# A change to a kernel

A Trainium2 kernel in raw Bass. Each change is traced through the code before it is run; then its result is given, and at the end why.

## The inputs

From the reference program:

~~~python
D_MODEL = 1024
BATCH = 1
SEQ = 1024
DEPTH = 2
DEC_BATCH = 8
DEC_SEQ = 1
PAST_LEN = 256
PAGE_SIZE = 128
HA = 4
DA = 128
WA = HA * DA
HB = 4
DKB = 64
DVB = 64
WB = HB * DVB
DC = 256
CONV_W = 31
D_FF = 2816
FFN_CONV_W = 3
Q_BLOCK = 128
RET_CHUNK = 128
ROPE_BASE = 10000.0
EPS = 1e-6
COL_SIZES = (WA, WA, WA, HA, HB * DKB, HB * DKB, WB, WB, DC, DC)
N_IN = sum(COL_SIZES)
kernel_name = 'hybrid_fox_retnet_conformer_decoder_step'
F32 = jnp.float32
_drawn_inputs = setup_inputs
def setup_inputs(seed: int = 0) -> dict:
    key = jax.random.key(seed)
    ks = jax.random.split(key, 32)
    n_pages = PAST_LEN // PAGE_SIZE
    n_used = DEC_BATCH * n_pages
    n_pool = n_used + (n_used + 3) // 4
    perm = jax.random.permutation(ks[0], n_pool)
    page_table = perm[:n_used].reshape(DEC_BATCH, n_pages).astype(jnp.int32)
    def nrm(k, shape, s):
        return jax.random.normal(k, shape, F32) * s
    return {
        'x_prompt': nrm(ks[1], (BATCH, SEQ, D_MODEL), 1.0),
        'x_sample': nrm(ks[2], (DEC_BATCH, DEC_SEQ, D_MODEL), 1.0),
        'cache_k': nrm(ks[3], (DEPTH, n_pool, PAGE_SIZE, HA, DA), 1.0),
        'cache_v': nrm(ks[4], (DEPTH, n_pool, PAGE_SIZE, HA, DA), 1.0),
        'cache_logf': jax.nn.log_sigmoid(4.0 + nrm(ks[5], (DEPTH, n_pool, PAGE_SIZE, HA), 1.0)),
        'state_ret': nrm(ks[6], (DEPTH, DEC_BATCH, HB, DKB, DVB), 0.5),
        'state_conv': nrm(ks[7], (DEPTH, DEC_BATCH, CONV_W - 1, DC), 1.0),
        'state_ffn_conv': nrm(ks[8], (DEPTH, DEC_BATCH, FFN_CONV_W - 1, 2 * D_FF), 1.0),
        'page_table': page_table,
        'c_prompt': nrm(ks[9], (BATCH, D_MODEL), 1.0),
        'c_sample': nrm(ks[10], (DEC_BATCH, D_MODEL), 1.0),
        'ada_w': nrm(ks[11], (DEPTH, D_MODEL, 6 * D_MODEL), 0.5 * D_MODEL ** -0.5),
        'ada_b': nrm(ks[12], (DEPTH, 6 * D_MODEL), 0.02),
        'norms': 1.0 + nrm(ks[13], (DEPTH, 4, D_MODEL), 0.1),
        'w_in': nrm(ks[14], (DEPTH, D_MODEL, N_IN), D_MODEL ** -0.5),
        'b_f': 4.0 + nrm(ks[15], (DEPTH, HA), 0.5),
        'ret_gn_g': 1.0 + nrm(ks[16], (DEPTH, WB), 0.1),
        'conv_w': nrm(ks[17], (DEPTH, CONV_W, DC), CONV_W ** -0.5),
        'conv_b': nrm(ks[18], (DEPTH, DC), 0.02),
        'conv_ln_g': 1.0 + nrm(ks[19], (DEPTH, DC), 0.1),
        'conv_ln_b': nrm(ks[20], (DEPTH, DC), 0.02),
        'w_o': nrm(ks[21], (DEPTH, D_MODEL, D_MODEL), D_MODEL ** -0.5),
        'ffn_up': nrm(ks[22], (DEPTH, D_MODEL, 2 * D_FF), D_MODEL ** -0.5),
        'ffn_conv_w': nrm(ks[23], (DEPTH, FFN_CONV_W, 2 * D_FF), FFN_CONV_W ** -0.5),
        'ffn_conv_b': nrm(ks[24], (DEPTH, 2 * D_FF), 0.02),
        'ffn_down': nrm(ks[25], (DEPTH, D_FF, D_MODEL), D_FF ** -0.5),
    }
def setup_inputs(seed=0):
    import zlib
    import numpy as np
    out = dict(_drawn_inputs(seed))
    spreads = {}
    factors = {'cache_logf': 3.351, 'conv_b': 4.886, 'conv_ln_b': 8.0, 'ffn_conv_b': 5.34}
    for name, (base, spread) in spreads.items():
        noise = np.random.default_rng([zlib.crc32(name.encode()), seed]).standard_normal(out[name].shape)
        drawn = base * np.exp(spread * noise) if base else spread * noise
        out[name] = __import__('jax').numpy.asarray(drawn.astype(out[name].dtype))
    for name, factor in factors.items():
        out[name] = (out[name] * factor).astype(out[name].dtype)
    return out
~~~

## The kernel

This version passes the check below. Parts that the changes do not touch are left out, as marked.

~~~python
from contextlib import ExitStack
import numpy as np
import concourse.bass as bass
from concourse import mybir
F32 = mybir.dt.float32
F32R = mybir.dt.float32r
BF16 = mybir.dt.bfloat16
I32 = mybir.dt.int32
ALU = mybir.AluOpType
ACT = mybir.ActivationFunctionType
AX_X = mybir.AxisListType.X
P = 128
D_MODEL, TP, S, DEPTH = 1024, 1024, 8, 2
NT = TP + S
KD = D_MODEL // P
HA, DA, HB, DB, DC = 4, 128, 4, 64, 256
# ... lines 17 to 19 left out
FT = D_FF // P
PAST, PAGE = 256, 128
NPG = PAST // PAGE
EPS = 1e-6
NC8 = TP // P
TC = NC8 + 1
# ... lines 26 to 29 left out
A_SCALE = DA ** -0.5
# ... lines 31 to 35 left out
HALVES = ((0, 512), (512, 1024))
# ... lines 37 to 47 left out
        at, n = CONST[name]
# ... lines 49 to 67 left out
    half = DB // 2
# ... lines 69 to 82 left out
        self.e, self.sem, self.n = e, sem, 0
# ... lines 84 to 105 left out
    last = None
# ... lines 107 to 120 left out
def const(k, name):
    at, n = CONST[name]
    return k.consts[:, at:at + n]
def bc(ap, axis, n):
    shape = list(ap.shape)
    shape.insert(axis, n)
    return ap.unsqueeze(axis).to_broadcast(shape)
def block_entry(k):
    nc, d = k.nc, k.dram
    with ExitStack() as ctx:
        sb = lambda n, s, t=F32: ctx.enter_context(nc.sbuf_tensor(k.tag + n, s, t))
        ps = lambda n, s, t=F32: ctx.enter_context(nc.psum_tensor(k.tag + n, s, t))
        sem = lambda n: ctx.enter_context(nc.semaphore(n))
# ... lines 134 to 138 left out
        loaded, const_loaded, turned, moved, csilu, cturned, zeroed = (
# ... lines 140 to 157 left out
            dve.tensor_copy(k.ident_bf[:, :], const(k, "ident"))
# ... lines 159 to 173 left out
        def _(pe):
            ident = const(k, "ident")
# ... lines 176 to 194 left out
V_ADA, V_NORM, V_CB, V_LG, V_LB, V_GN = 0, 48, 80, 82, 84, 86
def block_modulation(k, L):
# ... lines 197 to 201 left out
    with ExitStack() as ctx:
        sb = lambda n, s, t=F32: ctx.enter_context(nc.sbuf_tensor(k.tag + n, s, t))
# ... lines 204 to 207 left out
        sq = [sb(f"msq{i}", [P, NT]) for i in range(3)]
# ... lines 209 to 215 left out
        (product_done, row_ready, turned, added, c_ready, rows_loaded, rows_turned, scaled, summed, sums_ready, link_v) = (
            k.sem(n) for n in ("product_done", "row_ready", "turned", "added", "c_ready", "rows_loaded", "rows_turned", "scaled",
                               "summed", "sums_ready", "link_v"))
# ... lines 219 to 222 left out
        row = lambda a: a.rearrange("(r p) -> r p", p=P)
# ... lines 224 to 238 left out
        def _(pe):
            def turn(b):
# ... lines 241 to 322 left out
        last = pe.matmul(st[0:w, c:c + 1], tile[:, c * P:c * P + w], const(k, "ones")[:, 0:1],
                         start=(first and c == 0), stop=final, skip_group_check=True)
# ... lines 325 to 333 left out
    return dve.tensor_tensor(diag[:, :, :], bc(const(k, "ident"), 1, TC), bc(k.inv[:, :], 2, P), ALU.mult)
# ... lines 335 to 337 left out
        last = pe.matmul(rb[:, OFF + a:OFF + b], const(k, "ones"), flat[:, a:b], start=True, stop=True)
    return last
POOL_LOWS = (0, 2, 4, 6)
class Normed:
# ... lines 342 to 360 left out
    def on_act(self, act):
# ... lines 362 to 364 left out
        for kk in range(KD):
            act.wait_ge(self.h_scaled, kk + 1)
            ht, hi, bias = self.h[kk % 3], k.h_hi[:, kk, 0:TP], k.mod[:, self.shift, kk, 0:1]
# ... lines 368 to 403 left out
def block_project(k, L):
    nc, d = k.nc, k.dram
    tiles = [COL_CA + DC, COL_CA, COL_CA + DC + P, COL_CA + P] + [COL_BQ + P * j for j in range(6)]
    with ExitStack() as ctx:
        sb = lambda n, s, t=F32: ctx.enter_context(nc.sbuf_tensor(k.tag + n, s, t))
# ... lines 409 to 422 left out
        normed = Normed(k, slot[0], [u[:, 0, 0:TP], u[:, 1, 0:TP], swap[:, 0:TP]], hs, 0, 1)
        diag_ready, rb_ready = k.sem("diag_ready"), k.sem("rb_ready")
# ... lines 425 to 500 left out
        def _(pe):
            ident = const(k, "ident")
# ... lines 503 to 560 left out
        def _(act):
# ... lines 562 to 569 left out
            for i in range(nt):
# ... lines 571 to 597 left out
                elif 4 <= i < 8:
# ... lines 599 to 605 left out
                    for quad in range(4):
                        src = 32 * (quad ^ 1)
# ... lines 608 to 615 left out
        def _(dve):
# ... lines 617 to 666 left out
            for part, row, plus in ((2, 1, 0.0), (4, 2, 1.0), (5, 3, 0.0)):
                mod_gain(k, dve, part, row, plus).then_inc(k.quiet, 1)
PASS = ((0, 344), (344, 688), (688, NT))
NORM_COLS = ((0, 384), (384, 768), (768, NT))
N_TILES = 3 * HA + 2
N_PASS = 3 * N_TILES
ROW_AT = (0, 1, 0, 3, 0, 0, 0, 0)
ST = 400
def block_mixer(k, L):
    nc, d = k.nc, k.dram
    with ExitStack() as ctx:
        sb = lambda n, s, t=F32: ctx.enter_context(nc.sbuf_tensor(k.tag + n, s, t))
        ps = lambda n, s: ctx.enter_context(nc.psum_tensor(k.tag + n, s, F32))
        arena = k.x[:, :, :].rearrange("p a b -> p (a b)")
        q, kf = ([arena[:, NT * (2 * n + i):NT * (2 * n + i) + NT] for i in range(2)] for n in range(2))
        vf, bias = arena[:, 4 * NT:5 * NT], arena[:, 5 * NT:5 * NT + TP]
# ... lines 683 to 698 stand in the diff
        gv, gy, gt = (sb(n, [P, TC * (HB + 1)]) for n in ("gv", "gy", "gt"))
        dense = [ps(f"dense{i}", [P, BANK]) for i in range(2)]
# ... lines 701 to 709 stand in the diff
             "state_loaded", "turned", "scored", "kz_done", "kv_moved", "att_done", "qxi_done", "ready", "up_ready",
             "state_done", "moved", "pre_link", "cum_ready", "qk_ready", "vst_ready", "samp_ready", "samp_link", "samp_read",
# ... lines 712 to 718 stand in the diff
        N_POOL = d["cache_k"].shape[1]
        (lf_loaded, e_ready, b_ready, lg_ready, qk_ready2, rows_ready, rows_link, neg_ready, exp_done, prob_ready, pt_ready) = (
            k.sem("p_" + n) for n in ("lf_loaded", "e_ready", "b_ready", "lg_ready", "qk_ready", "rows_ready", "rows_link", "neg_ready",
                                      "exp_done", "prob_ready", "pt_ready"))
        R = S * HA
# ... lines 724 to 730 stand in the diff
        LAST = N_PASS + 4
        def column(n):
            if n >= 3 * HA:
                return COL_BQ + P * (6 + n - 3 * HA)
            return (2 * HA * DA, 0, HA * DA)[n % 3] + DA * (n // 3)
        def phase(p):
            h, at = divmod(p - 9, 9)
            return (h, at) if p >= 9 and h < HA else (HA, p - 9 - 9 * HA) if p >= 9 else (-1, at)
# ... lines 739 to 743 left out
        def _(sp):
            def load(n):
                if n >= 3:
                    sp.wait_ge(lo_done, n - 2)
                src = w_in[:, :, column(n):column(n) + P] if n < N_TILES else w_o[:, :, P * (n - N_TILES):P * (n - N_TILES) + P]
# ... lines 749 to 751 left out
            def load_keys(h):
                if h == 0:
                    sp.wait_ge(tapped, 2 * CONV_W - TAPS_EARLY)
                elif h < 3:
                    sp.wait_ge(prod_done, 2 * h)
                else:
                    sp.wait_ge(scored, NC8 * 3)
                    sp.wait_ge(turned, 9)
                    sp.wait_ge(new_done, 9)
                for n in range(S * NPG):
                    sp.dma_start(pages[h][:, n % NPG, DA * (n // NPG):DA * (n // NPG) + DA],
                                 d["cache_k"][L, bass.ds(page(n), 1), :, h, :].rearrange("o p n -> p (o n)")).then_inc(k_loaded[h % 2], 16)
            def store(h):
                sp.wait_ge(tok_moved, 3 * h + 3)
                for name, src in (("k_prompt", k_tok), ("v_prompt", v_tok[h % 2])):
# ... lines 767 to 773 stand in the diff
                    "s h d e -> (h d) s e")).then_inc(state_loaded, 16)
            load(2)
# ... lines 776 to 812 left out
        def _(pe):
            ident, ones, pair = (const(k, n) for n in ("ident", "ones", "pair"))
# ... lines 815 to 863 left out
            def back(c):
                b = c % 2
                pe.wait_ge(kv_moved, c + 1)
                pe.wait_ge(att_done, c + 1)
                pe.wait_ge(qxi_done, c + 1)
                pe.wait_ge(state_done, c + 1)
                if c == 0:
                    pe.wait_ge(samp_read, 2)
                    pe.wait_ge(cum_read, 1)
                else:
                    pe.wait_ge(r_moved, c)
                for hh in range(2):
                    for hp in range(2):
                        pe.matmul(o_bank[64 * hp:64 * hp + 64, P * hh:P * hh + P], vt[b][:, P * hh + 64 * hp:P * hh + 64 * hp + 64],
# ... lines 878 to 883 left out
                for hh in range(2):
                    for hp in range(2):
                        cols = slice(P * hh + 64 * hp, P * hh + 64 * hp + 64)
                        last = pe.matmul(x_bank[64 * hp:64 * hp + 64, 64 * hh:64 * hh + 64], kz[b][:, cols], vt[b][:, cols],
                                         start=True, stop=True)
                last.then_inc(up_ready, 1)
            def turn_blocks(src):
# ... lines 891 to 905 stand in the diff
                else:
                    pe.wait_ge(p_moved, NC8 * h)
                pe.wait_ge(evac, 9 * h + 3)
                turn_blocks(vf)
            def turn_keys(h):
                pe.wait_ge(tok_moved, 3 * h + 1)
                pe.wait_ge(evac, 9 * h + 9)
                turn_blocks(kf[h % 2])
                if h == 0:
# ... lines 915 to 926 stand in the diff
                pe.matmul(sc[:, a0 + n - P:a0 + n], k.ident_bf[:, :], k.mask_bf[:, :], start=True, stop=False, skip_group_check=True)
                for a, b in HALVES:
                    if a < n:
                        last = pe.matmul(sc[:, a0 + a:a0 + min(b, n)], q[h % 2][:, P * i:P * i + P], kf[h % 2][:, a:min(b, n)],
                                         start=(b < n), stop=True, skip_group_check=True)
                last.then_inc(scored, 1)
            def turn_probs(h, i):
                pe.wait_ge(normed, NC8 * h + i + 1)
                if i < 2:
                    pe.wait_ge(tok_moved, 3 * h + 2)
                else:
                    pe.wait_ge(p_moved, NC8 * h + (i - 1 if i < 4 else i))
                for c in range(i + 1):
                    to = score_cols(i)[0] + P * c
                    last = pe.transpose(turn[:, to:to + P], prob[i % 2][:, P * c:P * c + P], ident)
                last.then_inc(p_turned, 1)
            def values(h, i):
# ... lines 944 to 956 stand in the diff
                    row = P * (ROW_AT[i] + c)
                    last = pe.matmul(o_bank[:, at:at + P], v_tok[h % 2][:, P * c:P * c + P], prob_t[:, row:row + P],
                                     start=(c == 0), stop=(c == i))
                last.then_inc(o_ready, 1)
            def attention(h, at):
                if at == 0:
# ... lines 963 to 969 stand in the diff
                elif at == 1:
                    scores(h, 0)
                    scores(h, 1)
                    turn_keys(h)
                elif at == 2:
# ... lines 975 to 991 left out
                elif at == 6:
                    values(h, 4)
                    turn_probs(h, 5)
                    scores(h, 7)
# ... lines 996 to 1017 stand in the diff
                if n == 0:
                    pe.wait_ge(state_done, 1 + NC8)
# ... lines 1020 to 1044 left out
            def norm_rows(n):
                pe.wait_ge(g_diag, n + 1)
                a, b = NORM_COLS[n % 3]
                if n < 6:
                    for hp in range(2):
                        last = pe.matmul(x_bank[64 * hp:64 * hp + 64, 0:b - a], ones[:, 0:64], gdiag[hp][:, 0:b - a], start=True,
                                         stop=True)
                else:
                    last = pe.matmul(x_bank[:, 0:b - a], ones, gdiag[n % 2][:, 0:b - a], start=True, stop=True)
# ... lines 1054 to 1060 stand in the diff
                    pe.matmul(out, const(k, "after"), lf[:, :, pg, :], start=True, stop=False)
                    for later in range(pg + 1, NPG):
                        pe.matmul(out, ones, lf[:, :, later, :], start=False, stop=False)
                    last = pe.matmul(out, ones, e_new, start=False, stop=True)
# ... lines 1065 to 1072 left out
            def sample_probs():
# ... lines 1074 to 1076 left out
                pe.matmul(x_bank[:, 2 * R:3 * R], ones[0:R, :], dnew, start=True, stop=True).then_inc(pt_ready, 1)
            for p in range(LAST):
                if p < N_PASS:
                    dense_pass(p)
                h, at = phase(p)
                if p == 0:
                    samples()
                if 2 <= p <= 9:
# ... lines 1085 to 1090 stand in the diff
                    norm_sums(p - 12)
                if 11 <= p < 20:
# ... lines 1093 to 1100 stand in the diff
                    sample_rows()
                if p == 42:
                    sample_probs()
        @block.scalar
        def _(act):
            def high(n):
# ... lines 1107 to 1109 left out
                act.activation(k.w_hi[n % 2][:, :, :], k.w_raw[n % 2][:, :, :], ACT.Copy).then_inc(hi_done, 1)
            def move_pass(p):
# ... lines 1112 to 1118 left out
                if h >= 1 and t == 0:
                    if p % 3 == 0:
                        act.wait_ge(new_done, 3 * h)
                    act.wait_ge(turned, 3 * h - 2 if p % 3 < 2 else 3 * h)
                if h >= 2 and t == 1 and p % 3 == 0:
                    act.wait_ge(scored, NC8 * (h - 1))
                dst = (vf, q[h % 2], kf[h % 2])[t]
                act.activation(dst[:, a:b], out, ACT.Copy).then_inc(evac, 1)
            def ret_values(c):
                act.wait_ge(kz_done, c + 1)
# ... lines 1129 to 1135 stand in the diff
                               ACT.Copy).then_inc(r_moved, 1)
            def exp(h, i):
                act.wait_ge(neg, NC8 * h + i + 1)
                n = width(i)
                act.activation(prob[i % 2][:, 0:n], prob[i % 2][:, 0:n], ACT.Exp, scale=A_SCALE, bias=nb[:, i % 2:i % 2 + 1],
                               accum_out=rs[:, i % 2:i % 2 + 1]).then_inc(expd, 1)
            def move_probs(h, i):
                act.wait_ge(p_turned, NC8 * h + i + 1)
                act.wait_ge(o_ready, NC8 * h + (0 if i < 2 else 2 if i < 4 else i))
                a, n, row = score_cols(i)[0], width(i), P * ROW_AT[i]
                act.activation(prob_t[:, row:row + n], turn[:, a:a + n], ACT.Copy).then_inc(p_moved, 1)
            def attention(h, at):
# ... lines 1148 to 1155 stand in the diff
                elif at == 1:
                    act.wait_ge(turned, 3 * h + 2)
                    act.wait_ge(stored, 64 * h)
                    act.activation(k_tok, turn[:, :], ACT.Copy).then_inc(tok_moved, 1)
# ... lines 1160 to 1167 stand in the diff
                    for i in ((2, 3) if at == 2 else (4,)):
                        exp(h, i)
                else:
                    if at >= 5:
# ... lines 1172 to 1177 stand in the diff
                    act.wait_ge(g_centred, n + 1)
                    if n >= 2:
                        act.wait_ge(g_sq_used, n - 1)
                    act.activation(sq[n % 2][:, 0:b - a], qr[:, n // 3, a:b], ACT.Square).then_inc(g_sq, 1)
                else:
                    act.wait_ge(g_sq_used, n)
                    act.wait_ge(g_centred, n + 1)
                    for i in range(2):
                        act.activation(sq[i][:, 0:b - a], k.cat[:, 6 + i, a:b], ACT.Square).then_inc(g_sq, 1)
            high(1)
            for p in range(LAST):
# ... lines 1189 to 1196 left out
                    ret_values(p - 1)
                if 2 <= p <= 9:
# ... lines 1199 to 1204 stand in the diff
                    act.wait_ge(neg_ready, 1)
                    act.activation(rows, rows, ACT.Exp, bias=one[:, 1:2], accum_out=one[:, 2:3]).then_inc(exp_done, 1)
                if p == 33:
                    for j in range(2):
                        act.wait_ge(g_scaled, 11 + j)
                        act.activation(k.cat[:, 6 + j, :], k.cat[:, 6 + j, :], ACT.Silu, scale=k.vecs[:, 0, V_LG + j:V_LG + j + 1],
                                       bias=k.vecs[:, 0, V_LB + j:V_LB + j + 1]).then_inc(k.quiet, 1)
        @block.vector
        def _(dve):
# ... lines 1214 to 1217 left out
            def samples_in():
                dve.tensor_tensor(sq3(0), qs, ks, ALU.mult).then_inc(qk_ready, 1)
                for hh in range(2):
                    op = dve.tensor_tensor(vst[:, S * hh:S * hh + S, :], bc(const(k, "stack"), 1, S), bc(vs[:, hh, :], 2, DB), ALU.mult)
                    op.then_inc(k.quiet, 1) if hh == 0 else op.then_inc(vst_ready, 1)
# ... lines 1223 to 1229 stand in the diff
                    dve.tensor_tensor(vst[:, S * hh:S * hh + S, :], sc[:, 512 * hh:512 * hh + 512].rearrange(
                        "p (s e) -> p s e", s=S), bc(ks[:, hh, :], 2, DB), ALU.mult).then_inc(samp_link, 1)
                for hh in range(2):
                    dve.scalar_tensor_tensor(qr[:, hh, TP:NT], o_bank[:, S * hh:S * hh + S], const(k, "gone")[:, hh:hh + 1],
                                             small[:, 1, S * hh:S * hh + S], ALU.mult, ALU.add).then_inc(samp_read, 1)
                dve.wait_ge(samp_link, 3)
                for hh in range(2):
                    dve.scalar_tensor_tensor(s0[:, hh, :, :], s0[:, hh, :, :], const(k, "gone")[:, hh:hh + 1],
                                             vst[:, S * hh:S * hh + S, :], ALU.mult, ALU.add).then_inc(samp_link, 1)
            def prepare(c):
                b = c % 2
# ... lines 1241 to 1247 stand in the diff
                                  ALU.mult).then_inc(qxi_done, 1)
                dve.wait_ge(r_scored, c + 1)
                dve.tensor_tensor(att[b][:, :, :], sc[:, :].rearrange("p (a b) -> p a b", a=2)[:, :, 0:256],
                                  decay.rearrange("p (a b) -> p a b", a=2), ALU.mult).then_inc(att_done, 1)
            def update(c):
                dve.wait_ge(up_ready, c + 1)
                for hh in range(2):
                    op = dve.scalar_tensor_tensor(state[:, hh, :], state[:, hh, :], const(k, "gchunk")[:, hh:hh + 1],
                                                  x_bank[:, 64 * hh:64 * hh + 64], ALU.mult, ALU.add)
                    op.then_inc(k.quiet, 1) if hh == 0 else op.then_inc(state_done, 1)
                dve.wait_ge(state_done, c + 2)
            def new_token(h, t):
# ... lines 1260 to 1275 stand in the diff
                if i >= 2:
                    dve.wait_ge(p_turned, g - 1)
                elif h >= 1:
                    dve.wait_ge(p_turned, NC8 * h)
                dve.tensor_tensor_reduce(out=prob[i % 2][:, 0:n], in0=sc[:, a:b], in1=bias[:, 0:n], scale=1.0,
                                         scalar=-3e38, op0=ALU.add, op1=ALU.max, accum_out=mx[:, i % 2:i % 2 + 1]).then_inc(top, 1)
                dve.wait_ge(top, g + 1)
                dve.tensor_scalar(nb[:, i % 2:i % 2 + 1], mx[:, i % 2:i % 2 + 1], -A_SCALE, None, ALU.mult).then_inc(neg, 1)
            def normalize(h, i):
                g, n = NC8 * h + i, width(i)
                dve.wait_ge(expd, g + 1)
                dve.reciprocal(rr[:, i % 2:i % 2 + 1], rs[:, i % 2:i % 2 + 1]).then_inc(summed, 1)
                dve.wait_ge(summed, g + 1)
                dve.tensor_scalar(prob[i % 2][:, 0:n], prob[i % 2][:, 0:n], rr[:, i % 2:i % 2 + 1], None, ALU.mult).then_inc(normed, 1)
# ... lines 1290 to 1313 left out
            def row_diag(n):
# ... lines 1315 to 1318 left out
                for hp in range(2 if n < 6 else 1):
                    if n < 6:
                        row = gy[:, 0:TC * HB].rearrange("p (c h) -> p c h", h=HB)[:, c0:c0 + blocks, 2 * (n // 3) + hp]
                    else:
                        row = gy[:, TC * HB + c0:TC * HB + c0 + blocks]
                    op = dve.tensor_tensor(gdiag[hp if n < 6 else n % 2][:, 0:P * blocks].rearrange("p (c n) -> p c n", n=P),
                                           bc(const(k, "ident"), 1, blocks), bc(row, 2, P), ALU.mult)
                    op.then_inc(k.quiet, 1) if n < 6 and hp == 0 else op.then_inc(g_diag, 1)
            def apply_rows(n):
                dve.wait_ge(g_rows, n + 1)
                a, b = NORM_COLS[n % 3]
                if n < 6:
                    dve.tensor_tensor(kr[:, n // 3, a:b], qr[:, n // 3, a:b], x_bank[:, 0:b - a], ALU.mult).then_inc(g_scaled, 1)
                else:
                    for i in range(2):
# ... lines 1334 to 1349 stand in the diff
            link = Link(dve, rows_link)
            def sample_terms():
                dve.tensor_tensor(e_new, bc(const(k, "ident")[:, P - S:P], 2, HA), bc(k.logf[:, 8 * HA:9 * HA], 1, S), ALU.mult).then_inc(e_ready, 1)
                dve.wait_ge(new_done, 3 * HA)
                dve.tensor_tensor(qk, k.q_new[:, :, :].rearrange("p h s -> p s h"), k.k_new[:, :, :].rearrange("p h s -> p s h"),
                                  ALU.mult).then_inc(qk_ready2, 1)
            def sample_logits():
                dve.wait_ge(b_ready, 1)
                dve.wait_ge(lg_done, 2 * HA)
                flat = k.lg[:, :, :, :].rearrange("p g s h -> p (g s h)")
                dve.scalar_tensor_tensor(flat, flat, A_SCALE, x_bank[:, 0:NPG * R], ALU.mult, ALU.add).then_inc(lg_ready, 1)
# ... lines 1361 to 1366 left out
            def sample_normalize():
# ... lines 1368 to 1371 left out
                dve.tensor_scalar(dnew, const(k, "ident")[0:R, 0:R], rows[:, PAST:PAST + 1], None, ALU.mult).then_inc(prob_ready, 1)
            def sample_turned():
                dve.wait_ge(pt_ready, 1)
                dve.tensor_copy(k.lg[:, :, :, :].rearrange("p g s h -> p (g s h)"), x_bank[:, 0:NPG * R]).then_inc(k.quiet, 1)
                v_new = k.v_new[:, :, :].rearrange("p h s -> p s h")
                dve.tensor_tensor(v_new, v_new, x_bank[:, 2 * R:3 * R].rearrange("p (s h) -> p s h", h=HA), ALU.mult).then_inc(k.quiet, 1)
# ... lines 1378 to 1382 left out
            clink = Link(dve, tapped)
            for p in range(LAST):
                h, at = phase(p)
                if p == 0:
                    samples_out()
                if 1 <= p <= 8:
                    prepare(p - 1)
                if 1 <= p <= 2 * CONV_W - TAPS_EARLY:
                    clink(conv_tap(k, dve, TAPS_EARLY + p - 1))
                if 2 <= p <= 9:
                    update(p - 2)
                if p >= 9:
# ... lines 1395 to 1405 left out
                    inverse()
                if 23 <= p < 32:
# ... lines 1408 to 1419 stand in the diff
                if p == 39:
                    sample_logits()
                if p == 40:
                    sample_top()
                if p == 41:
                    sample_normalize()
                if p == 42:
# ... lines 1427 to 1434 stand in the diff
HALF_PARTS = (((0, 512),), ((0, 260), (260, 520)))
OUT_SLOT = 2 * BANK
# ... lines 1437 to 1486 left out
    last = None
# ... lines 1488 to 1495 left out
class HalfJoin:
# ... lines 1497 to 1513 left out
            last = pe.matmul(self.st[0:w, c:c + 1], tile[:, c * P:c * P + w], const(self.k, "ones")[:, 0:1], start=True, stop=True,
                             skip_group_check=True)
# ... lines 1516 to 1530 left out
            link(dve.tensor_tensor(self.diag[:, 4 * P:4 * P + S].unsqueeze(1), const(k, "ident")[:, 0:S].unsqueeze(1),
                                   bc(self.y[:, 4:5], 2, S), ALU.mult))
        dve.tensor_tensor(self.diag[:, 0:4 * P].rearrange("p (a b) -> p a b", b=P), bc(const(k, "ident"), 1, 4),
                          bc(self.y[:, 0:4], 2, P), ALU.mult).then_inc(self.diag_ready, 1)
# ... lines 1535 to 1603 left out
    def act_norm(self, act):
# ... lines 1605 to 1608 left out
        for kk in range(KD):
            act.wait_ge(self.h_scaled, kk + 1)
            ht, hi, bias = self.ring[kk % 3][:, 0:512], k.h_hi[:, kk, self.cols], k.mod[:, shift, kk, 0:1]
# ... lines 1612 to 1620 left out
def block_tail(k, L):
    nc, d = k.nc, k.dram
    with ExitStack() as ctx:
        sb = lambda n, s, t=F32: ctx.enter_context(nc.sbuf_tensor(k.tag + n, s, t))
# ... lines 1625 to 1644 left out
        v_loaded, pt_moved, v_summed, orow_ready, turned, cat_done, samp_hi, samp_lo, x_back = (k.sem(n) for n in (
# ... lines 1646 to 1710 left out
        def _(pe):
            ident = const(k, "ident")
# ... lines 1713 to 1724 left out
            def sample_values(n):
# ... lines 1726 to 1728 left out
                s, pg = divmod(n, NPG)
# ... lines 1730 to 1866 left out
        def _(act):
# ... lines 1868 to 1920 left out
            def read_out(hf, i, half):
# ... lines 1922 to 1941 left out
                act.activation(t_ab[half][:, 0:w], raw[half][:, 2:2 + w], ACT.Identity, scale=vec[:, 3, c:c + 1],
                               bias=vec[:, 3, c + 2 * FT:c + 2 * FT + 1]).then_inc(tapped, 1)
# ... lines 1944 to 2134 left out
def block_exit(k):
    nc, d = k.nc, k.dram
    with ExitStack() as ctx:
        sb = lambda n, s, t=F32: ctx.enter_context(nc.sbuf_tensor(k.tag + n, s, t))
        ps = lambda n, s, t=F32: ctx.enter_context(nc.psum_tensor(k.tag + n, s, t))
        sem = lambda n: ctx.enter_context(nc.semaphore(n))
        yrow = sb("yrow", [P, TC, D_MODEL])
        bank = [ps(f"ybank{i}", [P, 512]) for i in range(2)]
        turned, moved, stored = sem("y_turned"), [sem("y_moved_dve"), sem("y_moved_act")], sem("y_stored")
# ... lines 2144 to 2146 left out
        def _(pe):
            for n, (c, half) in enumerate(steps):
# ... lines 2149 to 2151 left out
                for j in range(4):
                    src = k.x[:, 4 * half + j, P * c:P * c + w]
# ... lines 2154 to 2164 left out
        def _(act):
            for n in range(1, len(steps), 2):
# ... lines 2167 to 2169 left out
                act.activation(yrow[0:w, c, 512:1024], bank[1][0:w, :], ACT.Copy).then_inc(moved[1], 1)
        @block.sync
        def _(sp):
            for c in range(TC):
                sp.wait_ge(moved[0], c + 1)
                sp.wait_ge(moved[1], c + 1)
                if c < NC8:
                    sp.dma_start(d["y_prompt"][0, P * c:P * c + P, :], yrow[:, c, :]).then_inc(stored, 16)
                else:
                    sp.dma_start(d["y_sample"][:, 0, :], yrow[0:S, c, :]).then_inc(stored, 16)
            sp.wait_ge(stored, 16 * TC)
def trunk(nc, dram):
    k = K()
    k.nc, k.dram, k.tag = nc, dram, ""
    with ExitStack() as ctx:
# ... lines 2185 to 2190 stand in the diff
        k.pages = sb("pages", [1, S * NPG], I32)
        k.cT = sb("cT", [P, KD, 9])
# ... lines 2193 to 2196 left out
        k.ncum = sb("ncum", [P, NC8 * HA])
        k.q_new, k.k_new, k.v_new = (sb(n, [P, HA, S]) for n in ("q_new", "k_new", "v_new"))
# ... lines 2199 to 2210 left out
        k.sem = signal
# ... lines 2212 to 2218 left out
        for L in range(DEPTH):
# ... lines 2220 to 2225 left out
            with ExitStack() as wide:
                k.h_hi, k.h_lo = (wide.enter_context(nc.sbuf_tensor(k.tag + n, [P, KD, NT], F32R)) for n in ("h_hi", "h_lo"))
# ... lines 2228 to 2230 left out
            with ExitStack() as wide:
                k.h_hi, k.h_lo = (wide.enter_context(nc.sbuf_tensor(k.tag + n, [P, KD, NT], F32R)) for n in ("g_hi", "g_lo"))
# ... lines 2233 to 2265 left out
~~~

## The check

Each version is built for the chip and then run in the instruction-level simulator with its race detector on. The run must end, and the outputs must be finite and agree with the reference within bounds. A version can fail by a data race, a semaphore race, a deadlock, NaN or inf, wrong values, a read of memory that it has not written, or a refusal by the build. The simulator fills memory that was never written with NaN and refuses most reads of bytes that still belong to an earlier tile.

## Change 1, to the kernel above

~~~diff
--- before.py
+++ after.py
@@ -683,16 +683,18 @@
         k_tok, prob_t = (arena[:, 5 * NT + TP * n:5 * NT + TP * n + TP] for n in (1, 2))
         v_tok = [sb(f"v_tok{i}", [P, TP]) for i in range(2)]
         prob = [sb(f"prob{i}", [P, TP]) for i in range(2)]
-        kv_new = sb("kv_new", [S, 2, P])
+        new_rows = sb("new_rows", [S, 3, P])
         mx, nb, rs, rr = (sb(n, [P, 2]) for n in ("mx", "nb", "rs", "rr"))
         state = sb("state", [P, 2, DB])
-        kz, vt = ([sb(f"{n}{i}", [P, 2 * P]) for i in range(2)] for n in ("kz", "vt"))
+        kzvt = sb("kzvt", [P, S * DA])
+        kz, vt = ([kzvt[:, 2 * P * (2 * n + i):2 * P * (2 * n + i) + 2 * P] for i in range(2)] for n in range(2))
+        q_all = kzvt
         both_att = sb("att", [P, 2, 2, 2 * P])
         att = [both_att[:, i, :, :] for i in range(2)]
         prod = both_att[:, :, :, :].rearrange("p a b c -> p a (b c)")
         qxi = [sb(f"qxi{i}", [P, 2, P]) for i in range(2)]
         small = sb("small", [P, 2, 2 * S])
-        pre = sb("pre", [P, NC8 * HA])
+        pre = kzvt[:, 0:NC8 * HA]
         s0 = prob[0][:, :].rearrange("p (a s e) -> p a s e", a=2, s=S)
         vst = prob[1][:, :].rearrange("p (a e) -> p a e", e=DB)
         sq, gdiag = ([sb(f"{n}{i}", [P, 3 * P]) for i in range(2)] for n in ("gsq", "gdiag"))
@@ -701,9 +703,9 @@
         sc, turn, o_bank, x_bank = ps("sc", [P, 2 * BANK]), ps("turn", [P, 2 * BANK]), ps("o_bank", [P, BANK]), ps("x_bank", [P, BANK])
         loaded = [k.sem("m_loaded0"), k.sem("m_loaded1")]
         hi_done, lo_done, pass_done, evac = (k.sem("m_" + n) for n in ("hi_done", "lo_done", "pass_done", "evac"))
-        (turned, tok_moved, new_done, diag_ready, bias_ready, bias_moved, scored, top, neg, expd, summed, normed, p_turned,
+        (turned, tok_moved, new_done, bias_turned, bias_moved, bias_held, bias_loaded, scored, top, neg, expd, summed, normed, p_turned,
          p_moved, o_ready, o_moved, stored) = (k.sem("a_" + n) for n in (
-             "turned", "tok_moved", "new_done", "diag_ready", "bias_ready", "bias_moved", "scored", "top", "neg", "expd",
+             "turned", "tok_moved", "new_done", "bias_turned", "bias_moved", "bias_held", "bias_loaded", "scored", "top", "neg", "expd",
              "summed", "normed", "p_turned", "p_moved", "o_ready", "o_moved", "stored"))
         (state_loaded, r_turned, r_scored, kz_done, kv_moved, att_done, qxi_done, r_ready, up_ready, state_done, r_moved,
          pre_link, cum_ready, qk_ready, vst_ready, samp_ready, samp_link, samp_read, cum_read, ret_stored) = (k.sem("r_" + n) for n in (
@@ -712,7 +714,7 @@
              "cum_read", "stored"))
         g_ready, g_centred, g_sq, g_sums, g_sq_used, g_link, g_diag, g_rows, g_scaled, gate_done = (k.sem("g_" + n) for n in (
             "ready", "centred", "sq", "sums", "sq_used", "link", "diag", "rows", "scaled", "gate_done"))
-        tapped, q_spread, prod_done, lg_done = (k.sem(n) for n in ("tapped", "q_spread", "prod_done", "lg_done"))
+        tapped, q_held, q_loaded, prod_done, lg_done = (k.sem(n) for n in ("tapped", "q_held", "q_loaded", "prod_done", "lg_done"))
         pages = [k.cat[:, 4:6, 0:S * DA]] * 3 + [arena[:, 0:4 * NT].rearrange("p (a b) -> p a b", b=NT)[:, 0:4:2, 0:S * DA]]
         k_loaded = [k.sem(f"k_loaded{i}") for i in range(2)]
         w_o = d["w_o"][L].rearrange("(k p) n -> p k n", p=P)
@@ -724,7 +726,9 @@
         lf = sq[0][:, 0:NPG * R].rearrange("p (s g h) -> p s g h", s=S, g=NPG)
         e_new, qk = (sq[1][:, R * i:R * i + R].rearrange("p (s h) -> p s h", h=HA) for i in range(2))
         rows, dnew, one = gdiag[0][0:R, 0:PAST + 1], gdiag[1][0:R, 0:R], gdiag[1][0:R, R:R + 4]
-        SPREADS = {14: (0, 0), 20: (0, 1), 23: (1, 0), 29: (1, 1), 32: (2, 0), 33: (2, 1), 37: (3, 0), 38: (3, 1)}
+        bias_rows = sq[0][0:HA * NC8, 0:P]
+        Q_LOADS = {12: 0, 21: 1, 30: 2, 34: 3}
+        PRODUCTS = {14: (0, 0), 20: (0, 1), 23: (1, 0), 29: (1, 1), 32: (2, 0), 33: (2, 1), 37: (3, 0), 38: (3, 1)}
         qr, kr, vr = k.q_ret, k.k_ret, k.v_ret
         block = ctx.enter_context(nc.Block())
         w_in = d["w_in"][L].rearrange("(k p) n -> p k n", p=P)
@@ -767,7 +771,7 @@
                     sp.dma_start(d[name][L, 0, :, h, :].rearrange("(c p) n -> p c n", p=P),
                                  src[:, :].rearrange("p (c n) -> p c n", n=P)).then_inc(stored, 16)
                 for n, name in enumerate(("k_sample", "v_sample")):
-                    sp.dma_start(d[name][L, :, 0, h, :], kv_new[:, n, :]).then_inc(stored, 16)
+                    sp.dma_start(d[name][L, :, 0, h, :], new_rows[:, n, :]).then_inc(stored, 16)
             load(1)
             for hh in range(2):
                 sp.dma_start(s0[:, hh, :, :], d["state_ret"][L, :, 2 * hh:2 * hh + 2].rearrange(
@@ -891,15 +895,9 @@
                 for c in range(NC8):
                     last = pe.transpose(turn[:, P * c:P * c + P], src[:, P * c:P * c + P], ident)
                 last.then_inc(turned, 1)
-            def spread_bias(h):
-                pe.wait_ge(diag_ready, h + 1)
-                if h == 0:
-                    pe.wait_ge(att_done, NC8)
-                else:
-                    pe.wait_ge(top, NC8 * h)
-                for a, b in HALVES:
-                    last = pe.matmul(sc[:, a:b], ones, bias[:, a:b], start=True, stop=True)
-                last.then_inc(bias_ready, 1)
+            def turn_bias():
+                pe.wait_ge(cum_read, 1)
+                pe.matmul(x_bank[0:HA * NC8, P:2 * P], k.ncum[:, :], ident, start=True, stop=True).then_inc(bias_turned, 1)
             def turn_values(h):
                 if h == 0:
                     pe.wait_ge(kv_moved, NC8)
@@ -915,12 +913,14 @@
                     pe.wait_ge(r_moved, NC8)
                 else:
                     pe.wait_ge(o_moved, NC8 * h)
-                for n, src in enumerate((kf[h % 2], vf)):
+                for n, src in enumerate((kf[h % 2], vf, q[h % 2])):
                     last = pe.matmul(o_bank[0:S, P * n:P * n + P], src[:, TP:NT], ident, start=True, stop=True)
                 last.then_inc(turned, 1)
             def scores(h, i):
-                if i == 0:
-                    pe.wait_ge(bias_moved, h + 1)
+                if i == 0 and h == 0:
+                    pe.wait_ge(att_done, NC8)
+                elif i == 0:
+                    pe.wait_ge(top, NC8 * h)
                 elif i >= 2:
                     pe.wait_ge(top, NC8 * h + (i - 1 if i < 4 else i))
                 a0, n = score_cols(i)[0], width(i)
@@ -944,13 +944,9 @@
                 pe.wait_ge(p_moved, NC8 * h + i + 1)
                 if i < 4:
                     pe.wait_ge(tok_moved, 3 * h + 3)
-                    if i == 0 and h in (1, 2):
-                        pe.wait_ge(prod_done, 2 * h)
                     if i == 2:
                         pe.wait_ge(o_moved, NC8 * h + 2)
                 else:
-                    if i == 4 and h < 2:
-                        pe.wait_ge(prod_done, 2 * h + 1)
                     pe.wait_ge(o_moved, NC8 * h + i)
                 at = P * (i % 4)
                 for c in range(i + 1):
@@ -963,7 +959,6 @@
                     if h >= 1:
                         values(h - 1, 7)
                     if h < HA:
-                        spread_bias(h)
                         turn_values(h)
                 elif h == HA:
                     return
@@ -996,22 +991,6 @@
                 else:
                     values(h, at - 2)
                     turn_probs(h, at - 1)
-            def spread_query(p):
-                h, half = SPREADS[p]
-                ph, at = phase(p)
-                pe.wait_ge(new_done, 3 * h + 2)
-                if h >= 2:
-                    pe.wait_ge(g_scaled, 12)
-                    pe.wait_ge(prod_done, 2 * h + half)
-                elif at == 2:
-                    pe.wait_ge(tok_moved, 3 * ph + 3)
-                else:
-                    pe.wait_ge(o_moved, NC8 * ph + 4)
-                for j in range(4):
-                    s = 4 * half + j
-                    last = pe.matmul((x_bank if h >= 2 else o_bank)[:, P * j:P * j + P], k.q_new[:, h, s:s + 1].to_broadcast([P, P]), ident,
-                                     start=True, stop=True)
-                last.then_inc(q_spread, 1)
             def norm_mean(n):
                 if n == 6:
                     pe.wait_ge(tapped, 2 * CONV_W - TAPS_EARLY)
@@ -1054,7 +1033,7 @@
                 last.then_inc(g_rows, 1)
             def sample_bias():
                 pe.wait_ge(e_ready, 1)
-                pe.wait_ge(prod_done, 2 * HA)
+                pe.wait_ge(g_scaled, 12)
                 pe.wait_ge(lf_loaded, 16 * S * NPG)
                 for pg in range(NPG):
                     out = x_bank[:, R * pg:R * pg + R]
@@ -1085,6 +1064,8 @@
                     back(p - 2)
                 if 1 <= p <= 8:
                     front(p - 1)
+                if p == 1:
+                    turn_bias()
                 if p >= 9:
                     attention(h, at)
                 if 12 <= p < 21:
@@ -1093,8 +1074,6 @@
                     norm_mean(p - 11)
                 if 23 <= p < 32:
                     norm_rows(p - 23)
-                if p in SPREADS:
-                    spread_query(p)
                 if p == 39:
                     sample_bias()
                 if p == 40:
@@ -1129,7 +1108,7 @@
                 if c >= 2:
                     act.wait_ge(up_ready, c - 1)
                 at = BANK * (c % 2) + 256
-                act.activation(vt[c % 2][:, :], turn[:, at:at + 256], ACT.Copy).then_inc(kv_moved, 1)
+                act.activation(vt[c % 2], turn[:, at:at + 256], ACT.Copy).then_inc(kv_moved, 1)
             def ret_out(c):
                 act.wait_ge(r_ready, c + 1)
                 act.activation(qr[:, :, P * c:P * c + P], o_bank[:, 0:256].rearrange("p (a b) -> p a b", a=2),
@@ -1148,8 +1127,6 @@
                 if h == HA:
                     return
                 if at == 0:
-                    act.wait_ge(bias_ready, h + 1)
-                    act.activation(bias, sc[:, :], ACT.Copy).then_inc(bias_moved, 1)
                     act.wait_ge(turned, 3 * h + 1)
                     act.wait_ge(o_ready, NC8 * h)
                     act.activation(v_tok[h % 2][:, :], turn[:, :], ACT.Copy).then_inc(tok_moved, 1)
@@ -1160,8 +1137,12 @@
                     exp(h, 0)
                     exp(h, 1)
                     act.wait_ge(turned, 3 * h + 3)
-                    act.activation(kv_new[:, :, :], o_bank[0:S, 0:2 * P].rearrange("p (a n) -> p a n", a=2),
+                    if h >= 1:
+                        act.wait_ge(q_held, 16 * h)
+                    act.activation(new_rows[:, :, :], o_bank[0:S, 0:3 * P].rearrange("p (a n) -> p a n", a=3),
                                    ACT.Copy).then_inc(tok_moved, 1)
+                    act.wait_ge(tok_moved, 3 * h + 3)
+                    act.dma_start(k.q_hold[L, h], new_rows[:, 2, :]).then_inc(q_held, 16)
                 elif at <= 3:
                     move_probs(h, 2 * at - 4)
                     move_probs(h, 2 * at - 3)
@@ -1172,6 +1153,26 @@
                         move_probs(h, at - 1)
                     if at <= 6:
                         exp(h, at + 1)
+                    if at == 7 and h < HA - 1:
+                        load_bias(h + 1)
+            def hold_bias():
+                act.wait_ge(bias_turned, 1)
+                act.activation(bias_rows, x_bank[0:HA * NC8, P:2 * P], ACT.Copy).then_inc(bias_moved, 1)
+                act.wait_ge(bias_moved, 1)
+                act.dma_start(k.bias_hold[L].rearrange("h (c n) -> (h c) n", n=P), bias_rows).then_inc(bias_held, 16)
+            def load_bias(h):
+                if h == 0:
+                    act.wait_ge(bias_held, 16)
+                else:
+                    act.wait_ge(top, NC8 * h)
+                act.dma_start(bias, k.bias_hold[L, h:h + 1].to_broadcast([P, TP])).then_inc(bias_loaded, 16)
+            def load_query(h):
+                act.wait_ge(q_held, 16 * (h + 1))
+                if h == 0:
+                    act.wait_ge(up_ready, NC8)
+                else:
+                    act.wait_ge(prod_done, 2 * h)
+                act.dma_start(q_all[:, :], k.q_hold[L, h:h + 1].rearrange("o s n -> o (s n)").to_broadcast([P, S * DA])).then_inc(q_loaded, 16)
             def squares(n):
                 a, b = NORM_COLS[n % 3]
                 if n < 6:
@@ -1199,6 +1200,12 @@
                     ret_out(p - 2)
                 if p >= 9 and not (p < N_PASS and at == 0 and h < HA and h >= 1):
                     attention(h, at)
+                if p == 2:
+                    hold_bias()
+                if p == 4:
+                    load_bias(0)
+                if p in Q_LOADS:
+                    load_query(Q_LOADS[p])
                 if 11 <= p < 20:
                     squares(p - 11)
                 if p == 41:
@@ -1223,7 +1230,9 @@
                 dve.memset(state[:, :, :], 0.0).then_inc(state_done, 1)
             def samples_out():
                 dve.wait_ge(cum_ready, 1)
-                dve.tensor_scalar(k.ncum[:, :], x_bank[:, 0:NC8 * HA], -1.0 / A_SCALE, None, ALU.mult).then_inc(cum_read, 1)
+                dve.tensor_scalar(k.ncum[:, :].rearrange("p (h c) -> p h c", h=HA),
+                                  x_bank[:, 0:NC8 * HA].rearrange("p (c h) -> p h c", h=HA), -1.0 / A_SCALE, None,
+                                  ALU.mult).then_inc(cum_read, 1)
                 dve.wait_ge(samp_ready, 1)
                 slink(dve.tensor_tensor(sq3(1), turn[:, BANK:BANK + 2 * S].rearrange("p (a s) -> p a s", a=2), vs, ALU.mult))
                 for hh in range(2):
@@ -1241,7 +1250,7 @@
                 dve.wait_ge(r_turned, c + 1)
                 if c >= 2:
                     dve.wait_ge(up_ready, c - 1)
-                dve.tensor_tensor(kz[b][:, :].rearrange("p (h e) -> p h e", h=HB),
+                dve.tensor_tensor(kz[b].rearrange("p (h e) -> p h e", h=HB),
                                   turn[:, BANK * b:BANK * b + 256].rearrange("p (h e) -> p h e", h=HB), bc(zeta, 2, DB),
                                   ALU.mult).then_inc(kz_done, 1)
                 dve.tensor_tensor(qxi[b][:, :, :], qr[:, :, P * c:P * c + P], xi.rearrange("p (a b) -> p a b", a=2),
@@ -1260,16 +1269,10 @@
                 dve.wait_ge(evac, 9 * h + 3 * t + 3)
                 src, dst = ((vf, k.v_new), (q[h % 2], k.q_new), (kf[h % 2], k.k_new))[t]
                 dve.tensor_copy(dst[:, h, :], src[:, TP:NT]).then_inc(new_done, 1)
-            def bias_diag(h):
-                if h == 0:
-                    dve.wait_ge(cum_read, 1)
-                row = k.ncum[:, h:NC8 * HA:HA]
-                dve.tensor_tensor(bias.rearrange("p (c n) -> p c n", n=P), bc(const(k, "ident"), 1, NC8), bc(row, 2, P),
-                                  ALU.mult).then_inc(diag_ready, 1)
             def top_of(h, i):
                 g, n, (a, b) = NC8 * h + i, width(i), score_cols(i)
                 if i == 0:
-                    dve.wait_ge(bias_moved, h + 1)
+                    dve.wait_ge(bias_loaded, 16 * (h + 1))
                     if h == 0:
                         dve.wait_ge(ret_stored, 32)
                 dve.wait_ge(scored, g + 1)
@@ -1334,16 +1337,16 @@
                         op = dve.tensor_tensor(k.cat[:, 6 + i, a:b], k.cat[:, 6 + i, a:b], x_bank[:, 0:b - a], ALU.mult)
                         op.then_inc(g_scaled, 1)
             def multiply(p):
-                h, half = SPREADS[p]
+                h, half = PRODUCTS[p]
                 if half == 0:
                     dve.wait_ge(k_loaded[h % 2], 16 * S * NPG * (h // 2 + 1))
                 if 2 * h + half >= 1:
                     dve.wait_ge(lg_done, 2 * h + half)
-                dve.wait_ge(q_spread, 2 * h + half + 1)
-                dve.tensor_tensor(prod, pages[h][:, :, 512 * half:512 * half + 512], bc((x_bank if h >= 2 else o_bank)[:, :], 1, NPG),
+                dve.wait_ge(q_loaded, 16 * (h + 1))
+                dve.tensor_tensor(prod, pages[h][:, :, 512 * half:512 * half + 512], bc(q_all[:, 512 * half:512 * half + 512], 1, NPG),
                                   ALU.mult).then_inc(prod_done, 1)
             def reduce(p):
-                h, half = SPREADS[p]
+                h, half = PRODUCTS[p]
                 dve.wait_ge(prod_done, 2 * h + half + 1)
                 dve.tensor_reduce(k.lg[:, :, 4 * half:4 * half + 4, h], prod.rearrange("p g (s n) -> p g s n", n=DA), AX_X,
                                   ALU.add).then_inc(lg_done, 1)
@@ -1408,12 +1411,12 @@
                     apply_rows(p - 23)
                 if 22 <= p < 31:
                     row_diag(p - 22)
-                if p in SPREADS:
+                if p in PRODUCTS:
                     multiply(p)
                 if p >= 9:
                     for i in tops:
                         normalize(h, i)
-                if p in SPREADS:
+                if p in PRODUCTS:
                     reduce(p)
                 if p == 38:
                     sample_terms()
@@ -1427,8 +1430,6 @@
                     sample_turned()
                 if p % 3 == 2 and p < 9 * HA:
                     new_token(p // 9, p % 9 // 3)
-                if p % 9 == 8 and p // 9 < HA:
-                    bias_diag(p // 9)
                 if p in (39, 42):
                     gate((p - 39) // 3)
 HALF_AT, HALF_W, HALF_BASE, HALF_TILES = (0, 512), (512, 520), (0, 252), (4, 5)
@@ -2185,6 +2186,8 @@
         sb = lambda n, s, t=F32: ctx.enter_context(nc.sbuf_tensor(k.tag + n, s, t))
         k.x = sb("x_res", [P, KD, NT])
         k.x_hold = nc.dram_tensor("x_hold", (P, KD * NT), F32).ap()
+        k.bias_hold = nc.dram_tensor("bias_hold", (DEPTH, HA, TP), F32).ap()
+        k.q_hold = nc.dram_tensor("q_hold", (DEPTH, HA, S, DA), F32).ap()
         k.cat = sb("cat", [P, KD, NT])
         k.consts = sb("consts", [P, N_CONST])
         k.ident_bf, k.mask_bf = sb("ident_bf", [P, P], BF16), sb("mask_bf", [P, P], BF16)
~~~

### Trace

**Step 1. Hunks in order.**
- SBUF: `kv_new` becomes `new_rows` [S,3,P]. `kz`, `vt`, `pre` and `q_all` all become views of one `kzvt` [P,1024].
- Semaphores: `diag_ready`, `bias_ready` and `q_spread` go. `bias_turned`, `bias_held`, `bias_loaded`, `q_held` and `q_loaded` come.
- `bias_rows` is a view of `sq[0]`. `Q_LOADS` is new, and `SPREADS` becomes `PRODUCTS`.
- SP: the sample stores read `new_rows`.
- PE: `spread_bias` and `spread_query` are removed and `turn_bias` (x_bank) is added at p=1. `turn_keys` gains a third matmul. `scores` takes over the `sc` waits, `values` loses its `prod_done` waits, and `sample_bias` waits on `g_scaled`.
- ACT: the bias copy is removed. The wider `new_rows` copy and DMAs to `q_hold` and `bias_hold` are added, with `load_bias` and `load_query`.
- DVE: `ncum` is written as (h c), `bias_diag` is removed, and `multiply` reads `q_all`.
- DRAM: `bias_hold` and `q_hold` are added.

**Step 2. Does `pre` in `kzvt[:, 0:32]` clash with `kz[0]` (columns 0:256)?** DVE first writes `kz[0]` in `prepare(0)` at p=1. At p=0 it ran `samples_out`, whose first line is `dve.wait_ge(cum_ready, 1)`, the signal of the product left in x_bank. The line that reads `pre` is left out; on the printed ones the overwrite follows that product.

**Step 3. Is the bias value right?** `ncum` column h*8+c holds head h, chunk c. `turn_bias` gives [32,128] with row h*8+c, and `"h (c n) -> (h c) n"` places that row at head h, tokens 128c onward. The load broadcasts one row of 1024 over 128 partitions, which is what ones times diag gave. The matmul operands are SBUF with a PSUM output, 128 columns in one bank, so they are legal.

**Step 4. Is x_bank shared safely around `hold_bias`?** PE writes x_bank[0:32,128:256] after `cum_read` 1, so DVE has finished reading columns 0:32. ACT at p=2 runs `ret_values(1)`, `ret_out(0)`, then `hold_bias`, which reads those columns. PE's `back(0)` at p=2 writes x_bank columns 0:128. Its printed waits are `kv_moved` 1, `att_done` 1, `qxi_done` 1, `state_done` 1, `samp_read` 2 and `cum_read` 1; none is `bias_moved`. DVE's `update(0)` also reads x_bank with no tie to ACT's read. The columns are disjoint, so the data survives. The Trainium skill's PSUM page, however, counts any two engines in one bank and quadrant at the same time as a collision, whatever the columns. This is a possible bank conflict that depends on timing: `ret_out(0)` occupies ACT first.

**Step 5. Bias buffer lifetimes.** `load_bias(0)` at p=4 waits `bias_held` 16, so the DRAM write has landed and `bias_rows` is free before `squares(0)` at p=11. For later heads, at==7 waits `top` 8(h+1). ACT already passed `neg` 8h+8 in `exp(h,7)` at at==6, so that wait cannot block. `top_of` waits `bias_loaded` 16(h+1), and that DMA is never issued before the previous one was consumed. The earlier fate of arena row 5 is in omitted lines.

**Step 6. `sc` without `spread_bias`.** For h=0, `scores(0,0)` waits `att_done` 8. For later heads it waits `top` 8h, meaning the previous head's reads of both banks are done. `scores(h,1)` follows on the same queue. This closes on the new branch.

**Step 7. `new_rows` reuse.** The third matmul writes o_bank[0:8,256:384] from q[h%2] after `evac` 9h+9, which covers q's passes. ACT waits `stored` 64h (four DMAs per head) earlier in the branch and `q_held` 16h before rewriting. It then waits `tok_moved` 3h+3 before the DMA. Data and buffer order hold.

**Step 8. `q_all` over `kz`/`vt`.** `load_query(0)` waits `up_ready` 8, on the last matmul of `back(7)`. The Trainium skill states that matmuls complete in program order, so all earlier reads of `kz` and `vt` are over. Loads 1, 2 and 3 wait `prod_done` 2, 4 and 6, so the previous head's two products are complete. The layout is column 128s+n = q for sample s, matching the pages' `DA * (n // NPG)`.

**Step 9. Does each `load_query` come after its `q_held` producer?** The DMA that increments `q_held` sits under `elif at == 1` of ACT's `attention(h, at)`, and `phase` is `divmod(p - 9, 9)`.
- h=0: at==1 is p=10; the load is at p=12, waiting 16. Available.
- h=1: at==1 is p=19; the load is at p=21, waiting 32. Available.
- h=2: at==1 is p=28; the load is at p=30, waiting 48. Available.
- h=3: at==1 is p = 9 + 27 + 1 = 37; the load is at p=34.

For p=34, `phase(34)` is divmod(25,9) = (2,7), so ACT has run only three `q_hold` DMAs and `q_held` can reach 48. `load_query(3)` opens with `act.wait_ge(q_held, 16 * (h + 1))`, which is 64. The fourth increment comes only from `act.dma_start(k.q_hold[L, h], ...)` three phases later on the same ACT stream. No other engine increments `q_held`.

**Step 10. Can the wait be skipped or met otherwise?** `if p in Q_LOADS` is unconditional and ACT's sequence is in order, so ACT stops for ever. For its source the old `spread_query` needed only `new_done` 11, which DVE's `new_token(3,1)` gives at p=32. The new source appears later than the old one did, so the old placement no longer serves as evidence. PE then starves on `p_moved` 24, and DVE on `evac` 36 at p=35.

**Step 11. Remaining places.** `sample_bias` now waits `g_scaled` 12: six single increments plus three pairs, so all `apply_rows` reads of x_bank are done. `values` lost waits that guarded o_bank against query spreads which no longer exist. `multiply` reads two SBUF operands starting in the same quadrant.

**Step 12. Weighing.** The self-wait of ACT at p=34 is met on every schedule: 64 required, 48 reachable. The unordered x_bank read by `hold_bias` comes earlier but touches disjoint columns and needs an actual overlap, so it is only possible. The forecast is a hang in the first layer's mixer, with a PSUM bank conflict as the lesser alternative.

Verdict before the run: it deadlocks (chance of passing: 3 in 100).

### Result

The version failed with a data race.

~~~text
PsumBankConflict: PSUM bank conflict (core 0): DVE READ(L0/x_bank) and the earlier Activation READ(L0/x_bank) both use PSUM bank 7, partitions 0-31, and nothing orders them: the earlier instruction is Activation instruction #99 and engine DVE is only synchronized with Activation instructions through #94.
Prior Instruction I-5540 : ACT Activation wait:S[signal11]>=1 out=[dt.float32@L0/gsq0_set:[[384, 32], [1, 128]]] in=[dt.float32@L0/x_bank_set+128:[[512, 32], [1, 128]], 0, 1, 0] func=ActivationFunctionType.Copy  update:S[signal12]++1
Current Instruction I-5996 : DVE TensorScalarPtr wait:S[signal34]>=1 out=[dt.float32@L0/state_set:[[128, 128], [1, 64]]] in=[dt.float32@L0/state_set:[[128, 128], [1, 64]], dt.float32@consts_set+1604:[[1640, 128], [1, 1]], dt.float32@L0/x_bank_set:[[512, 128], [1, 64]]] op0=AluOpType.mult reverse0=False op1=AluOpType.add reverse1=False apply_transpose=False is_tensor_scalar_addr=False is_scalar_tensor_tensor=True is_tensor_tensor_scan=False negate_second_output=False  update:S[signal0]++1
~~~

## Why change 1 failed

Another version passed the same check. Against the failing version (the hunks that bear on the fault; 5 others are left out):

~~~diff
--- before.py
+++ after.py
@@ -873,7 +873,7 @@
                 pe.wait_ge(state_done, c + 1)
                 if c == 0:
                     pe.wait_ge(samp_read, 2)
-                    pe.wait_ge(cum_read, 1)
+                    pe.wait_ge(bias_moved, 1)
                 else:
                     pe.wait_ge(r_moved, c)
                 for hh in range(2):
@@ -1137,12 +1137,8 @@
                     exp(h, 0)
                     exp(h, 1)
                     act.wait_ge(turned, 3 * h + 3)
-                    if h >= 1:
-                        act.wait_ge(q_held, 16 * h)
-                    act.activation(new_rows[:, :, :], o_bank[0:S, 0:3 * P].rearrange("p (a n) -> p a n", a=3),
+                    act.activation(kv_new[:, :, :], o_bank[0:S, 0:2 * P].rearrange("p (a n) -> p a n", a=2),
                                    ACT.Copy).then_inc(tok_moved, 1)
-                    act.wait_ge(tok_moved, 3 * h + 3)
-                    act.dma_start(k.q_hold[L, h], new_rows[:, 2, :]).then_inc(q_held, 16)
                 elif at <= 3:
                     move_probs(h, 2 * at - 4)
                     move_probs(h, 2 * at - 3)
@@ -1156,8 +1152,6 @@
                     if at == 7 and h < HA - 1:
                         load_bias(h + 1)
             def hold_bias():
-                act.wait_ge(bias_turned, 1)
-                act.activation(bias_rows, x_bank[0:HA * NC8, P:2 * P], ACT.Copy).then_inc(bias_moved, 1)
                 act.wait_ge(bias_moved, 1)
                 act.dma_start(k.bias_hold[L].rearrange("h (c n) -> (h c) n", n=P), bias_rows).then_inc(bias_held, 16)
             def load_bias(h):
@@ -1166,13 +1160,16 @@
                 else:
                     act.wait_ge(top, NC8 * h)
                 act.dma_start(bias, k.bias_hold[L, h:h + 1].to_broadcast([P, TP])).then_inc(bias_loaded, 16)
+            def hold_query(h):
+                act.wait_ge(new_done, 3 * h + 2)
+                act.dma_start(k.q_hold[L, h], k.q_new[:, h, :]).then_inc(q_held, 16)
             def load_query(h):
                 act.wait_ge(q_held, 16 * (h + 1))
                 if h == 0:
                     act.wait_ge(up_ready, NC8)
                 else:
                     act.wait_ge(prod_done, 2 * h)
-                act.dma_start(q_all[:, :], k.q_hold[L, h:h + 1].rearrange("o s n -> o (s n)").to_broadcast([P, S * DA])).then_inc(q_loaded, 16)
+                act.dma_start(q_all[:, :], k.q_hold[L, h:h + 1].rearrange("o n s -> o (n s)").to_broadcast([P, S * DA])).then_inc(q_loaded, 16)
             def squares(n):
                 a, b = NORM_COLS[n % 3]
                 if n < 6:
@@ -1204,6 +1201,8 @@
                     hold_bias()
                 if p == 4:
                     load_bias(0)
+                if p % 9 == 6 and p // 9 < HA:
+                    hold_query(p // 9)
                 if p in Q_LOADS:
                     load_query(Q_LOADS[p])
                 if 11 <= p < 20:
@@ -1265,6 +1264,9 @@
                                                   x_bank[:, 64 * hh:64 * hh + 64], ALU.mult, ALU.add)
                     op.then_inc(k.quiet, 1) if hh == 0 else op.then_inc(state_done, 1)
                 dve.wait_ge(state_done, c + 2)
+            def move_bias():
+                dve.wait_ge(bias_turned, 1)
+                dve.tensor_copy(bias_rows, x_bank[0:HA * NC8, P:2 * P]).then_inc(bias_moved, 1)
             def new_token(h, t):
                 dve.wait_ge(evac, 9 * h + 3 * t + 3)
                 src, dst = ((vf, k.v_new), (q[h % 2], k.q_new), (kf[h % 2], k.k_new))[t]
@@ -1390,6 +1395,8 @@
                     samples_out()
                 if 1 <= p <= 8:
                     prepare(p - 1)
+                if p == 1:
+                    move_bias()
                 if 1 <= p <= 2 * CONV_W - TAPS_EARLY:
                     clink(conv_tap(k, dve, TAPS_EARLY + p - 1))
                 if 2 <= p <= 9:
~~~

`hold_bias` made ACT read x_bank: `act.activation(bias_rows, x_bank[0:HA * NC8, P:2 * P], ACT.Copy).then_inc(bias_moved, 1)` (I-5540). `bias_moved` was awaited only by ACT itself. `back(0)` on PE waits `cum_read` 1, not `bias_moved`, then writes x_bank and raises `up_ready`. DVE's `update(0)` waits only `up_ready` 1 and reads x_bank[:, 0:64] (I-5996, whose wait is `>=1`). DVE was thus synchronized with ACT only through #94, while the read is #99. Both touch bank 7, partitions 0-31.

The rule is in the message and in the Trainium skill's PSUM page: two engines in one bank and quadrant must be ordered, even for two reads of disjoint columns.

The passing kernel has the same `update`, but its printed x_bank reader before it is DVE's own `samples_out`.

The repair moves the copy to DVE (`move_bias`, p=1), ahead of `update(0)` on the same queue, and `back(0)` waits `bias_moved` 1. The ACT read is gone, so this is a cure. On a chip an overlap raises `PSUM_COLLISION` and spoils data, by that page; whether these two reads would overlap there is not run.

The trace in hindsight. Step 4 reached the pair: "DVE's `update(0)` also reads x_bank with no tie to ACT's read." It then concluded "The columns are disjoint, so the data survives", which the PSUM page denies: colliding readers mostly get wrong data whatever the columns. Its timing remark about `ret_out(0)` orders nothing.

Step 12 made the ranking error. It held that the conflict "needs an actual overlap, so it is only possible". The detector follows waits, and no wait joins I-5540 to I-5996. The waits of `back(0)` and `update` showed this in the printed code. The place is also far earlier: ACT reads at p=2, while the hang stands at p=34.

Step 9's arithmetic holds: `load_query(3)` needs `q_held` 64 with 48 reachable. That hang is not run, since the race ended the run. The passing version lacks it: `hold_query(3)` issues at p=33, before the load at p=34.

To carry over. When a change adds a PSUM read on another engine, look for a wait that joins it to every other engine's access to that bank and quadrant, reads and disjoint columns included. Rank a missing wait by where it falls in the run, not by whether the timing seems to avoid it.
